# A change to a kernel

A Trainium2 kernel in raw Bass. Each change is traced through the code before it is run; then its result is given, and at the end why.

## The inputs

From the reference program:

~~~python
D_MODEL = 2048
BATCH = 1
SEQ = 256
DEPTH = 1
N_MIXERS = 2
N_META = 16
CONV_WIDTH = 31
HEAD_DIM = 64
N_HEADS = D_MODEL // HEAD_DIM
N_KV_HEADS = N_HEADS // 8
GROUP = N_HEADS // N_KV_HEADS
WINDOW = 128
BLOCK = 128
N_BUCKETS = 32
MAX_DISTANCE = 128
D_FF = ((8 * D_MODEL + 3 * 256 - 1) // (3 * 256)) * 256
QKV_WIDTH = (N_HEADS + 2 * N_KV_HEADS) * HEAD_DIM
RMS_EPS = 1e-6
LN_EPS = 1e-5
NEG_INF = -1e30
CHUNK = 64
CONV_WIDTH_2 = 1024
CONV_K = 3
SGU_WIDTH = 1024
SGU_HEADS = 8
SGU_HEAD_DIM = SGU_WIDTH // SGU_HEADS
SGU_BLOCK = 128
N_BRANCH = 2
IN_COLS = 3 * CONV_WIDTH_2 + 2 * SGU_WIDTH + N_BRANCH * D_MODEL
N_GROUPS = 4
EXPERTS_PER_GROUP = 4
N_EXPERTS = N_GROUPS * EXPERTS_PER_GROUP
TOP_K_INNER = 2
D_EXPERT = D_MODEL // 4
EPS = 1e-6
_drawn_inputs = setup_inputs
def setup_inputs(seed=0):
    out = dict(first_inputs(seed))
    for name, value in second_inputs(seed + 1).items():
        if name != "x":
            out[name + "_2"] = value
    return out
def setup_inputs(seed=0):
    import zlib
    import numpy as np
    out = dict(_drawn_inputs(seed))
    spreads = {}
    factors = {'norm_ffn_post': 3.191,
     'norm_mix_g_2': 3.529,
     'sgu_ln_g_2': 8.0,
     'sgu_ln_b_2': 29.941,
     'sgu_b_s_2': 6.987,
     'norm_ffn_g_2': 4.716,
     'b_router_group_2': 4.571,
     'b_router_expert_2': 64.0,
     'norm_final_g_2': 7.892}
    for name, (base, spread) in spreads.items():
        noise = np.random.default_rng([zlib.crc32(name.encode()), seed]).standard_normal(out[name].shape)
        drawn = base * np.exp(spread * noise) if base else spread * noise
        out[name] = jnp.asarray(drawn.astype(out[name].dtype))
    for name, factor in factors.items():
        out[name] = (out[name] * factor).astype(out[name].dtype)
    return out
~~~

## The kernel

This version passes the check below. Parts that the changes do not touch are left out, as marked.

~~~python
from contextlib import ExitStack, contextmanager
import concourse.bass as bass
from concourse import mybir
ALU = mybir.AluOpType
ACT = mybir.ActivationFunctionType
AX_X = mybir.AxisListType.X
F32 = mybir.dt.float32
F32R = mybir.dt.float32r
BF16 = mybir.dt.bfloat16
I32 = mybir.dt.int32
P = 128
PANEL = 2048
RING = 4
SLOTS = 6
BANK = 512
ds = bass.ds
class Tally:
    def __init__(self, sem):
        self.sem, self.base, self.k = sem, 0, 0
    def mark(self, instruction):
        instruction.then_inc(self.sem, 1)
        self.k += 1
    def wait(self, eng, back=0):
        eng.wait_ge(self.sem, self.base + (self.k - back))
@contextmanager
def rounds(eng, count, *counted):
    before = [t.k for t, _ in counted]
# ... lines 28 to 42 left out
):
    D = x.shape[2]
    T = x.shape[1]
# ... lines 46 to 48 left out
    TOK = T // P
    NC = D // BANK
# ... lines 51 to 55 left out
    CW = conv_w_2.shape[2]
    CT = CW // P
    SW = sgu_ln_g_2.shape[1]
# ... lines 59 to 65 left out
    ET = DE // P
# ... lines 67 to 69 left out
    assert T == 2 * P and D == PANEL and SW == HEADS * P and SBLK == P and PAD >= 0 and CW == SW
    A = 0
    B = A + 2 * KT
    C = B + KT
    DN = C + 2 * FT
    ZV = DN + FT
    CH = ZV + 8
    BG = CH + 2 * CT
    U = BG + CT
    GT = U + CT
    UP = GT + 2 * KT
    G = UP + 2 * CT
    MOE = G + KT
# ... lines 83 to 89 stand in the diff
    F_END = F_UP + 4 * CT
    ctx = ExitStack()
    with ctx:
        arena_at = -(-nc.sbuf_base // 32) * 32
        def sb(name, shape, dt=F32):
            return ctx.enter_context(nc.sbuf_tensor(name, shape, dt))
        def sem(name):
            return ctx.enter_context(nc.semaphore(name))
        BIG = FT * T
        big = sb("big", [P, BIG])
        MR = 2 * KT * P + 2 * D + 2 * P + 2 * P + 2 * 2 * ET * P
        moe_r = nc.alloc_sbuf_tensor_at("moe_r", [P, MR], F32R, offset=arena_at)
        moe_f = nc.alloc_sbuf_tensor_at("moe_f", [P, BIG - MR], F32, offset=arena_at + 4 * MR)
        raw = sb("raw", [P, RING, PANEL])
        whi = sb("whi", [P, 2, PANEL], F32R)
        wlo = sb("wlo", [P, 2, PANEL], F32R)
        xT = sb("xT", [P, KT * 2 * TM], F32R)
        h = sb("h", [P, TOK, D])
        tmp = sb("tmp", [P, TOK, D])
        gB = sb("gB", [P, D])
# ... lines 110 to 112 left out
        ones = sb("ones", [P, P])
# ... lines 114 to 120 left out
        zrow = sb("zrow", [1, BANK], BF16)
        ps = ctx.enter_context(nc.psum_tensor("ps", [P, 8, BANK], F32))
# ... lines 123 to 130 left out
        cv = big[:, conv_at:conv_at + KT * T].rearrange("p (k c) -> p k c", k=KT)
# ... lines 132 to 143 left out
        xs = wk[:, 2 * T:5 * T].rearrange("p (s c) -> p s c", s=3)
        sg = wk[:, 5 * T:7 * T].rearrange("p (s c) -> p s c", s=2)
        sgA = wk[:, 0:2 * TM].rearrange("p (s c) -> p s c", s=2)
        meanb, rstdb = wk[:, 0:T], wk[:, T:2 * T]
# ... lines 148 to 153 left out
        osq = [tmp[:, 1, 2 * DE:2 * DE + BANK], tmp[:, 1, 2 * DE + BANK:2 * DE + 2 * BANK], wk[:, BANK:2 * BANK], wk[:, 2 * BANK:3 * BANK]]
        INFO, INFOS = 96, 100
        S_at = 2 * KT * P + 2 * D
        Sel = moe_r[:, S_at:S_at + 2 * P].rearrange("p (t c) -> p t c", t=TOK)
        hT_at = S_at + 4 * P
        hT, hT_last = (moe_r[:, hT_at + b * 2 * ET * P:hT_at + (b + 1) * 2 * ET * P].rearrange("p (o k c) -> p o k c", o=2, k=ET)
                       for b in range(2))
        iota = moe_f[:, 0:P]
        tok_rows = tmp[:, 0, :]
        gsl = tmp[:, 1, 0:DE]
        hid = tmp[:, 1, DE:2 * DE]
        V_PRE, V_BIN, V_BDW, V_LG, V_LB, V_FPRE, V_MIX2 = 0, 16, 48, 64, 80, 96, 112
        V_DW = P
        V_CW2 = 5 * P
        V_FG2 = V_CW2 + 3 * CT
# ... lines 169 to 175 stand in the diff
        negK = big[:, sq_at + 2 * T:sq_at + 3 * T]
        assert sq_at + 3 * T <= BIG
# ... lines 178 to 183 stand in the diff
        RS2, BIAS2 = 52, 54
        rsB = (tmp[:, 0, 0:T], big[:, pext_at + 2 * (T + 2):pext_at + 2 * (T + 2) + T])
        rs_d = tmp[:, 1, 0:T].rearrange("p (t c) -> p t c", t=TOK)
        assert pext_at + 2 * (T + 2) + T <= BIG
        usq_scr = big[:, 0:8 * BANK].rearrange("p (b c) -> p b c", b=8)
        x_d = tmp[:, 0, 0:T].rearrange("p (t c) -> p t c", t=TOK)
        meta_d = tmp[0:META, 0, T:T + META]
        FIRST_ROWS, FIRST_TURN = (4, 5, 6, 7), (3, 1, 2, 4)
        OHG = TOK * (GROUPS + EXPERTS) + 2 + 2 * 4 * TOK
        GATE = OHG + 4 * 4 * TOK
        assert MOE % RING == 0 and (3 * ET) % SLOTS == 0 and JOB % SLOTS == 0
        def expert_raw(s):
            return raw[:, s % SLOTS, :] if s % SLOTS < RING else more_raw[:, s % SLOTS - RING, :]
        def expert_whi(s):
            return whi[:, s % 3, :] if s % 3 < 2 else third[:, 0, :]
# ... lines 199 to 203 left out
        hi_ready = sem("hi_ready")
        lo_pool = sem("lo_pool")
        lo_ready = sem("lo_ready")
        mm_done = sem("mm_done")
# ... lines 208 to 214 left out
        gain_in = sem("gain_in")
# ... lines 216 to 220 left out
        ws_ready = sem("ws_ready")
# ... lines 222 to 233 left out
        pe_taps = sem("pe_taps")
        prod_ready = sem("prod_ready")
        pool_conv = sem("pool_conv")
        shift_sum = sem("shift_sum")
        shift_ready = sem("shift_ready")
        recentred = sem("recentred")
        biasK_ready = sem("biasK_ready")
        biasK_read = sem("biasK_read")
        sq_ready = sem("sq_ready")
        prod_added = sem("prod_added")
        acc_clear = sem("acc_clear")
        sq_added = sem("sq_added")
        last_prod = sem("last_prod")
        last_pool = sem("last_pool")
# ... lines 248 to 253 stand in the diff
        open_done = sem("open_done")
        act_hi = sem("act_hi")
        act_lo = sem("act_lo")
        tok_done = sem("tok_done")
        post_done = sem("post_done")
        feat_half = sem("feat_half")
        feat_free = sem("feat_free")
        sig_c = sem("sig_c")
        hid_ready = sem("hid_ready")
        vsq = sem("vsq")
        varg = sem("varg")
# ... lines 265 to 336 left out
        dve_own = sem("dve_own")
# ... lines 338 to 343 left out
        def _(sp):
            def panel(n, s, src, rows, first=False):
                slot = s % RING
                if not first:
                    if isinstance(n, int) and n + s - RING < B:
                        sp.wait_ge(lo_pool, n + s - RING + 1)
                    else:
                        sp.wait_ge(lo_ready, n + (s - RING - B + 1))
                dst = raw[:, slot, :].rearrange("p (k c) -> p k c", c=rows)
                sp.dma_start(dst, src).then_inc(raw_in[slot], 16)
# ... lines 354 to 374 left out
            with sp.Fori(1, B // 4) as r:
                n = r * 4
                for s in range(4):
# ... lines 378 to 381 left out
                    sp.dma_start(dst, columns(w_in, n * (P // 2) + (g * D + m * P))).then_inc(raw_in[slot], 16)
# ... lines 383 to 400 left out
            with sp.Fori(0, (8) // 4) as r:
                j = r * 4
                for s in range(4):
                    src = w_in_2[0, ds((j + s) * (2 * P), 2 * P), 3 * CW + SW:3 * CW + 2 * SW]
# ... lines 405 to 425 left out
            def expert_panel(n, s, src, width, first=False):
                if first and s < RING:
                    sp.wait_ge(lo_ready, n + (s - RING - B + 1))
                elif first and s < SLOTS:
                    sp.wait_ge(mm_done, G)
                else:
                    sp.wait_ge(lo_ready, n + (s - SLOTS - B + 1))
                sp.dma_start(expert_raw(s).rearrange("p (k c) -> p k c", c=width), src).then_inc(raw_in[s % SLOTS], 16)
            def expert_in(w, n, s0, e, first=False):
                for q in range(4):
                    src = w[ds(e * D + q * (ET * P), ET * P), :].rearrange("(a p k) f -> p a (k f)", a=1, p=P)
# ... lines 437 to 460 left out
        def _(pool):
            own = Tally(pool_own)
            own.mark(pool.memset(ident[:, :], 0.0))
            pool.memset(ones[:, :], 1.0).then_inc(ones_ready, 1)
            pool.memset(zrow[:, :], 0.0).then_inc(ones_ready, 1)
            own.wait(pool)
# ... lines 467 to 472 left out
            def panel_lo(g, s):
                pool.wait_ge(hi_ready, g * 4 + (s + 1))
                pool.tensor_tensor(wlo[:, s % 2, :], raw[:, s, :], whi[:, s % 2, :], ALU.subtract).then_inc(lo_pool, 1)
# ... lines 476 to 481 left out
            def join_prods(g, back):
                pool.wait_ge(prod_ready, g * 4 + (4 - 4 * back))
                pool.tensor_tensor(prods[0], prods[0], prods[1], ALU.add).then_inc(prod_added, 1)
            def add_prod(g, back):
                pool.wait_ge(conv_done, g * 2 + (2 - 2 * back))
                pool.wait_ge(prod_added, g + (1 - back))
                x = pair_of(g, back)
                pool.tensor_tensor(x, x, pair3(prods[0]), ALU.add).then_inc(pool_conv, 1)
            def recentre(p):
# ... lines 491 to 493 left out
                pool.tensor_tensor(x, x, negK.rearrange("p (a c) -> p a c", a=1).to_broadcast([P, 2, T]), ALU.add).then_inc(recentred, 1)
            def add_sq(g, back):
# ... lines 496 to 500 left out
                pool.tensor_tensor(sq_acc, sq_acc, sq_buf, ALU.add).then_inc(sq_added, 1)
# ... lines 502 to 509 left out
            pool.dma_start(gB[:, :], conv_b_out.to_broadcast([P, D])).then_inc(gain_in, 16)
# ... lines 511 to 525 left out
            with pool.Fori(4, PAIRS) as g:
                panel_lo(g, 0)
                join_prods(g, 2)
                panel_lo(g, 1)
                add_prod(g, 2)
                panel_lo(g, 2)
                add_sq(g, 3)
                panel_lo(g, 3)
            def join_last(i):
                pool.wait_ge(last_prod, 2 * i + 2)
                if i > 1:
                    pool.wait_ge(last_pool, i - 1)
                pool.tensor_tensor(last_prods[0], last_prods[0], last_prods[i], ALU.add).then_inc(last_pool, 1)
            join_prods(PAIRS, 2)
            add_sq(PAIRS, 3)
# ... lines 541 to 551 stand in the diff
                pool.wait_ge(hi_ready, n + s + 1)
                pool.tensor_tensor(wlo[:, s, :], raw[:, s, :], whi[:, s, :], ALU.subtract).then_inc(lo_pool, 1)
            lo(C, 0, 8)
            lo(C, 1, 8)
            pool.wait_ge(post_done, 8)
            pool.dma_start(gB[:, :], norm_ffn_post.to_broadcast([P, D])).then_inc(gain_in, 16)
            lo(ZV, 0, 16)
            lo(ZV, 1, 16)
            pool.wait_ge(post_done, 16)
            pool.dma_start(gB[:, 0:SW], sgu_ln_g_2.to_broadcast([P, SW])).then_inc(gain_in, 16)
            pool.dma_start(gB[:, SW:2 * SW], sgu_ln_b_2.to_broadcast([P, SW])).then_inc(gain_in, 16)
            pool.wait_ge(v_ready, 2)
            pool.dma_start(gB[:, :], norm_ffn_g_2.to_broadcast([P, D])).then_inc(gain_in, 16)
# ... lines 565 to 571 left out
            own.wait(pool)
            pool.affine_select(out=wsT[:, 0, :], in_=wsT[:, 0, :], compare_op=ALU.is_gt, fill=0.0, base=0,
                               pattern=[[1, P]], channel_multiplier=-1).then_inc(tri_ready, 1)
            pool.wait_ge(mm_done, G)
            pool.iota(iota.bitcast(I32), pattern=[[1, P]], base=1, channel_multiplier=0).then_inc(tri_ready, 1)
            pool.iota(sti[:, 3:3 + TOK], pattern=[[-P, TOK]], base=2 * T, channel_multiplier=-1).then_inc(tri_ready, 1)
            for s in range(2):
                pool.wait_ge(add_done, 16 + NC * (s + 1))
                pool.dma_start(h_rows[s * P:(s + 1) * P, :], h[:, s, :]).then_inc(rows_saved, 16)
                pool.wait_ge(hi_ready, MOE + s + 1)
                pool.tensor_tensor(wlo[:, s, :], raw[:, s, :], whi[:, s, :], ALU.subtract).then_inc(lo_pool, 1)
            pool.wait_ge(gath_done, NC)
            pool.dma_start(gF, norm_final_g_2.rearrange("(a d) -> a d", a=1).to_broadcast([P, D])).then_inc(final_in, 16)
# ... lines 585 to 605 left out
        def _(a):
            own = Tally(act_own)
            fn = nc.scalar.activation
            def hi(n, s):
                if not (isinstance(n, int) and n + s < 2):
                    a.wait_ge(mm_done, n + (s - 1))
                a.wait_ge(raw_in[s % RING], n * 4 + (16 * (s // RING) + 16))
                fn(whi[:, s % 2, :], raw[:, s % RING, :], ACT.Copy).then_inc(hi_ready, 1)
            def expert_hi(n, s, r):
                if isinstance(n, int) and n == MOE and s == 2:
                    a.wait_ge(gath_done, NC)
                else:
                    a.wait_ge(whi_used, n + (s - 2 - MOE))
                    a.wait_ge(lo_ready, n + (s - 2 - B))
                a.wait_ge(raw_in[s % SLOTS], expert_landed(s, r))
                fn(expert_whi(s), expert_raw(s), ACT.Copy).then_inc(hi_ready, 1)
            def root(src, dst, scale, eps):
                fn(dst, src, ACT.Sqrt, bias=eps, scale=scale).then_inc(root_ready, 1)
# ... lines 624 to 628 left out
            a.dma_start(gB[0:META, :], meta_tokens).then_inc(meta_in, 16)
# ... lines 630 to 642 left out
            for k in range(KT):
# ... lines 644 to 648 left out
                fn(xTA[:, k, 0:TM], ps[:, k % 4, 0:TM], ACT.Copy,
                   scale=vcol[:, V_PRE + k:V_PRE + k + 1]).then_inc(xhi_ready, 1)
# ... lines 651 to 673 left out
            def pair_bias(g):
                if isinstance(g, int) and g == 2:
                    a.wait_ge(shift_sum, 1)
                    fn(negK, ps[:, 0, 0:T], ACT.Copy, scale=-1.0 / (2 * P)).then_inc(shift_ready, 1)
                    a.wait_ge(shift_ready, 1)
                else:
                    a.wait_ge(biasK_read, g - 2)
                for m in range(2):
                    fn(biasK[:, m, :], negK, ACT.Identity, bias=vcol[:, ds(g * 2 + (V_BDW + m), 1)]).then_inc(biasK_ready, 1)
            def a_group(g, tasks=()):
                for s in range(4):
# ... lines 685 to 688 left out
                    if s % 2:
                        fn(sgA[:, m, :], ps[:, 4 + s, 0:TM], ACT.Sigmoid,
                           bias=vcol[:, ds(g * 2 + (V_BIN + KT + m), 1)]).then_inc(sig_a, 1)
# ... lines 692 to 695 left out
            def diagonals(first, count):
                for i in range(first, first + count):
                    m, q = divmod(i, PE_LAST)
                    fn(diag[:, i, :], ident[:, :], ACT.Copy,
                       scale=tap_col(PAIRS, 1, m, TAPS - PE_LAST + q)).then_inc(diag_ready, 1)
# ... lines 701 to 722 left out
            pair_sq(PAIRS, 3)
            for i in range(POOL_LAST):
                if i == 3:
                    a.wait_ge(pool_conv, PAIRS - 1)
                if i == 1:
                    a.wait_ge(ws_turned, 1)
                    for b in range(2):
                        fn(wsT[:, 4 * b:4 * b + 4, :].rearrange("p h i -> p (h i)"), ps[:, 4 + b, :], ACT.Copy).then_inc(ws_ready, 1)
                for m in range(2):
                    a.wait_ge(glu_done, PAIRS * 2 + m + 1)
                    fn(last_prods[i][:, m * T:(m + 1) * T], pair_u(PAIRS, 1, m, DVE_LAST + i), ACT.Copy,
# ... lines 734 to 739 stand in the diff
                a.wait_ge(conv_done, 2 * PAIRS - 1 + m)
                fn(sq_buf[:, m * T:(m + 1) * T], cv[:, 2 * PAIRS - 2 + m, :], ACT.Square).then_inc(sq_ready, 1)
            a.wait_ge(ln_var, 1)
            root(rstdb, rstdb, 1.0, st[:, LN_EPS_AT:LN_EPS_AT + 1])
            fn(st[:, WARM + 4:WARM + 5], st[:, EPS_AT:EPS_AT + 1], ACT.Sigmoid)
            def silu_tile(j, s):
                a.wait_ge(z_ready, j + (s + 1))
                a.wait_ge(u_ready, j + (s - 1 + 2))
                fn(sg[:, s % 2, :], xs[:, s % 2, :], ACT.Sigmoid).then_inc(zs_ready, 1)
            def split_act(src, step, s, panel, ready=None):
                if ready is not None:
                    a.wait_ge(ready[0], ready[1])
                if panel is not None:
                    a.wait_ge(mm_done, panel - 1)
                fn(act[:, s % 2, 0, :], src, ACT.Copy).then_inc(act_hi, 1)
            def tile_of(v, j, s):
# ... lines 756 to 764 stand in the diff
                for s in range(4):
                    if not (last and s >= 2):
                        hi(j + B, s + 2)
                    if not (last and s >= 2):
                        split_act(xs[:, s % 2, :], S_B, s, None, (u_ready, j + (s + 3 + 2)))
                    if not last:
                        silu_tile(j, s + 4)
            with a.Fori(0, (KT - 4) // 4) as r:
                j = r * 4
                b_group(j)
            b_group(KT - 4, last=True)
            def post(q, n):
                warm(q)
                for b in range(TOK * NC):
                    if b < TOK * NC - 1:
                        a.wait_ge(tok_done, 7 * q + b + 1)
                    else:
                        a.wait_ge(mm_done, n)
# ... lines 783 to 789 left out
            def row_squares(q, t):
                a.wait_ge(add_done, 8 * q + NC * (t + 1))
                fn(tmp[:, t, :], h[:, t, :], ACT.Square, accum_out=st[:, SS + t:SS + t + 1]).then_inc(ssq_ready, 1)
# ... lines 793 to 796 left out
            def pre(ssq_at, added):
                for t in range(TOK):
                    a.wait_ge(add_done, added - 4 * (TOK - 1 - t))
                    fn(tmp[:, t, :], h[:, t, :], ACT.Square, accum_out=st[:, SS + t:SS + t + 1]).then_inc(ssq_ready, 1)
                    a.wait_ge(ssq_ready, ssq_at + t + 1)
                    root(st[:, SS + t:SS + t + 1], st[:, RT + t:RT + t + 1], 1.0 / D, st[:, EPS_AT:EPS_AT + 1])
            def turn(count, gain, bank, n, panels):
                for k in range(KT):
# ... lines 805 to 808 left out
                    fn(xT5[:, k, 0:T], ps[:, b, k % 2 * T:k % 2 * T + T], ACT.Copy,
                       scale=vcol[:, gain + k:gain + k + 1]).then_inc(xhi_ready, 1)
# ... lines 811 to 816 left out
            def half(f, s, bank):
                a.wait_ge(feat_free, f + (s + 4 - 1))
                fn(t1[:, s % 2, :], ps[:, bank, T:2 * T], ACT.Copy).then_inc(feat_half, 1)
            def c_group(g, first=False):
                for s in range(4):
                    a.wait_ge(mm_done, g * 4 + (C + s + 1))
# ... lines 823 to 825 left out
                    if s % 2:
                        a.wait_ge(feat_free, g * 4 + (F_C + s + 4))
                        a.wait_ge(hid_ready, g * 2 + (s // 2 + 2 - 1))
                        fn(sg[:, s // 2, :], xs[:, s // 2, :], ACT.Sigmoid).then_inc(sig_c, 1)
# ... lines 830 to 835 left out
            def rows(n0, src, step, count, ready):
# ... lines 837 to 841 left out
                a.wait_ge(ready[0], ready[1])
# ... lines 843 to 858 left out
            def v_sigmoids(bs):
                for b in bs:
                    a.wait_ge(varg, b + 1)
                    fn(vscr[:, b * BANK:(b + 1) * BANK], vscr[:, b * BANK:(b + 1) * BANK], ACT.Sigmoid).then_inc(vsig, 1)
            def halves(n0, f0, j, first=False):
                for s in range(4):
                    a.wait_ge(mm_done, j + (n0 + s + 1))
# ... lines 866 to 877 left out
            with a.Fori(0, (CT) // 4) as r:
                j = r * 4
                for s in range(4):
                    f = F_E + U - CH
                    a.wait_ge(mm_done, j + (U + s + 1))
# ... lines 883 to 885 left out
                    fn(sg[:, s % 2, :], xs[:, s % 2, :], ACT.Square).then_inc(usq, 1)
                    a.wait_ge(uarg, j + (s + 1))
                    fn(sg[:, s % 2, :], sg[:, s % 2, :], ACT.Sigmoid).then_inc(usig, 1)
            a.sem_inc(gate_ready, 2)
            def gt_group(j, m, last=False):
                for s in range(4):
                    f = F_E + GT - CH
                    a.wait_ge(mm_done, j + (GT + s + 1))
# ... lines 894 to 897 left out
                    fn(tile_of(tiles, j, s), xs[:, s % 2, :], ACT.Sigmoid).then_inc(gate_ready, 1)
# ... lines 899 to 1046 left out
            def job(jb, more=True):
                n = jb * JOB + MOE
                rj = jb * (JOB // SLOTS)
                for s in range(2):
                    a.wait_ge(mm_done, n + (s - 2))
                    a.wait_ge(raw_in[s], expert_landed(s, rj))
                    fn(whi[:, s, :], expert_raw(s), ACT.Copy).then_inc(hi_ready, 1)
# ... lines 1054 to 1069 left out
            for c in range(2):
                a.wait_ge(z_gained, c + 1)
                fn(orow[:, c * BANK:(c + 1) * BANK], tok_rows[:, c * BANK:(c + 1) * BANK], ACT.Copy, scale=st[:, RS:RS + 1]).then_inc(o_done, 1)
        @block.vector
        def _(v):
            own = Tally(dve_own)
            V = nc.vector
            def lo(n, s):
                v.wait_ge(hi_ready, n + (s + 1))
                V.tensor_tensor(wlo[:, s % 2, :], raw[:, s % RING, :], whi[:, s % 2, :], ALU.subtract).then_inc(lo_ready, 1)
            def expert_lo(n, s):
                v.wait_ge(mm_done, n + (s - 2))
                v.wait_ge(hi_ready, n + (s + 1))
                V.tensor_tensor(expert_wlo(s), expert_raw(s), expert_whi(s), ALU.subtract).then_inc(lo_ready, 1)
# ... lines 1084 to 1094 left out
            V.tensor_tensor(tmp[0:META, 1, :], gB[0:META, :], gB[0:META, :], ALU.mult).then_inc(meta_sq, 1)
            v.wait_ge(meta_sq, 1)
            V.reduce_sum(st[0:META, SS + 2:SS + 3], tmp[0:META, 1, :], AX_X).then_inc(meta_sq, 1)
# ... lines 1098 to 1100 left out
            V.reciprocal(st[:, RS:RS + 3], st[:, RT:RT + 3]).then_inc(scale_ready, 1)
# ... lines 1102 to 1105 left out
            for k in range(KT):
                v.wait_ge(xhi_ready, k + 1)
                V.scalar_tensor_tensor(out=xTA[:, k, TM:2 * TM], in0=ps[:, k % 4, 0:TM],
                                       scalar=vcol[:, V_PRE + k:V_PRE + k + 1], in1=xTA[:, k, 0:TM],
                                       op0=ALU.mult, op1=ALU.subtract).then_inc(xlo_ready, 1)
# ... lines 1111 to 1115 left out
            def glu(g, m):
                v.wait_ge(sig_a, g * 2 + (m + 1))
                V.scalar_tensor_tensor(out=uext[:, ds(g * 2 + m, 1), PAD:EXT].rearrange("p a c -> p (a c)"),
                                       in0=ps[:, 4 + 2 * m, 0:TM], scalar=vcol[:, ds(g * 2 + (V_BIN + m), 1)],
                                       in1=sgA[:, m, :], op0=ALU.add, op1=ALU.mult).then_inc(glu_done, 1)
            def conv_pair(g, b, taps, shifted=True, last=False):
                dsts = [cv[:, ds(g * 2 + (2 * b + m), 1), :].rearrange("p a c -> p (a c)") for m in range(2)]
                accs = [ps[:, 1, m * T:(m + 1) * T] for m in range(2)]
                for tap in range(taps):
                    if tap == TAPS // 2 and not last:
                        glu(g + (b + 1), 0)
                    for m in range(2):
                        src = uext[:, ds(g * 2 + (2 * b + m), 1), tap:tap + T].rearrange("p a c -> p (a c)")
                        w = vcol[:, ds(g * 2 + (2 * b + V_DW + tap * KT + m), 1)]
                        if tap == 0:
                            if not (isinstance(g, int) and g + b == 0):
                                v.wait_ge(conv_done, g * 2 + (2 * b + m - 1))
                            v.wait_ge(glu_done, g * 2 + (2 * b + m + 1 + 2))
                            if shifted:
                                v.wait_ge(biasK_ready, g * 2 + (2 * b - 4 + 2))
                                ins = V.scalar_tensor_tensor(out=accs[m], in0=src, scalar=w, in1=biasK[:, m, :], op0=ALU.mult, op1=ALU.add)
                            else:
                                ins = V.tensor_scalar(accs[m], src, w, vcol[:, ds(g * 2 + (2 * b + V_BDW + m), 1)], ALU.mult, ALU.add)
                        else:
                            final = tap == taps - 1 and not last
                            own.wait(v, 0 if final and m else 1)
                            if final:
                                V.scalar_tensor_tensor(out=dsts[m], in0=src, scalar=w, in1=accs[m], op0=ALU.mult, op1=ALU.add).then_inc(conv_done, 1)
                                continue
                            ins = V.scalar_tensor_tensor(out=accs[m], in0=src, scalar=w, in1=accs[m], op0=ALU.mult, op1=ALU.add)
                        own.mark(ins)
                    if tap == 2 and shifted:
                        v.sem_inc(biasK_read, 1)
                if not last:
# ... lines 1150 to 1162 stand in the diff
            conv_pair(0, 1, TAPS - 2, shifted=False)
# ... lines 1164 to 1175 stand in the diff
                if not (isinstance(j, int) and j + s < 2):
                    v.wait_ge(act_lo, j + (s - 1))
                own.mark(V.tensor_tensor(t, tile_of(cv, j, s), meanb, ALU.subtract))
            def norm_tile(j, s, centred=False):
                t = xs[:, s % 2, :]
                if not centred:
                    norm_mean(j, s)
                own.wait(v)
                own.mark(V.tensor_tensor(t, t, rstdb, ALU.mult))
                own.wait(v)
                gcol = vcol[:, ds(j + (V_LG + s), 1)]
                bcol = vcol[:, ds(j + (V_LB + s), 1)]
                V.tensor_scalar(t, t, gcol, bcol, ALU.mult, ALU.add).then_inc(z_ready, 1)
# ... lines 1189 to 1197 stand in the diff
                V.tensor_tensor(t, t, sg[:, s % 2, :], ALU.mult).then_inc(u_ready, 1)
# ... lines 1199 to 1209 stand in the diff
                norm_tile(0, s)
                silu_tile(0, s)
            def b_group(j, last=False):
                for s in range(4):
                    if not (last and s >= 2):
                        split_act(xs[:, s % 2, :], s, j + (S_B + s + 3))
                    if not last:
                        norm_tile(j, s + 4)
                    if not (last and s >= 2):
                        lo(j + B, s + 2)
                    if not last:
                        silu_tile(j, s + 4)
            v.wait_ge(ws_ready, 2)
            V.memset(wsT[HALF:P, :, 0:HALF], 0.0).then_inc(ws_ready, 1)
# ... lines 1224 to 1226 left out
            def post(q, gain):
                def gained(b):
                    v.wait_ge(ssq_ready, 2 + 10 * q + b + 1)
                    t, c = divmod(b, NC)
                    V.tensor_tensor(tmp[:, t, c * BANK:(c + 1) * BANK], ps[:, b, :],
                                    gB[:, c * BANK:(c + 1) * BANK], ALU.mult).then_inc(post_done, 1)
                def added(t):
                    v.wait_ge(root_ready, 2 + 4 * q + t + 1)
                    own.mark(V.reciprocal(st[:, RS + t:RS + t + 1], st[:, RT + t:RT + t + 1]))
                    own.wait(v)
                    v.wait_ge(post_done, 8 * q + NC * (t + 1))
                    for c in range(NC):
                        hc = h[:, t, c * BANK:(c + 1) * BANK]
                        V.scalar_tensor_tensor(out=hc, in0=tmp[:, t, c * BANK:(c + 1) * BANK], scalar=st[:, RS + t:RS + t + 1],
                                               in1=hc, op0=ALU.mult, op1=ALU.add).then_inc(add_done, 1)
                v.wait_ge(gain_in, gain)
# ... lines 1243 to 1252 left out
            def row_scales(q):
                for t in range(TOK):
                    v.wait_ge(root_ready, 2 + 4 * q + 2 + t + 1)
                    V.reciprocal(st[:, RS2 + t:RS2 + t + 1], st[:, RT + t:RT + t + 1]).then_inc(rs_ready, 1)
# ... lines 1257 to 1262 left out
            def pool_lo(count):
                v.wait_ge(lo_pool, count)
                v.sem_inc(lo_ready, 1)
# ... lines 1266 to 1268 left out
            def pre(ssq_at, root_at, gain=None):
                for t in range(TOK):
# ... lines 1271 to 1273 left out
                    own.wait(v)
                    if gain is None:
                        V.tensor_scalar(tmp[:, t, :], h[:, t, :], st[:, RS + t:RS + t + 1], None, ALU.mult).then_inc(xn_ready, 1)
                    else:
                        v.wait_ge(gain_in, gain)
                        V.scalar_tensor_tensor(out=tmp[:, t, :], in0=h[:, t, :], scalar=st[:, RS + t:RS + t + 1],
                                               in1=gB[:, :], op0=ALU.mult, op1=ALU.mult).then_inc(xn_ready, 1)
            def turn(count, gain, bank):
                for k in range(KT):
                    v.wait_ge(xhi_ready, KT * count + k + 1 + (k + 1) % 2)
                    b = bank + k // 2 % 4
                    V.scalar_tensor_tensor(out=xT5[:, k, T:2 * T], in0=ps[:, b, k % 2 * T:k % 2 * T + T],
                                           scalar=vcol[:, gain + k:gain + k + 1], in1=xT5[:, k, 0:T],
                                           op0=ALU.mult, op1=ALU.subtract).then_inc(xlo_ready, 1)
# ... lines 1288 to 1298 left out
            own.wait(v)
            def joined(f, s, bank, dst, scaled=None):
                v.wait_ge(feat_half, f + (s + 1))
                ins = V.tensor_tensor(dst, ps[:, bank, 0:T], t1[:, s % 2, :], ALU.add)
                if scaled is not None:
                    own.mark(ins)
                    own.wait(v)
                    ins = V.tensor_tensor(dst, dst, rsB[scaled], ALU.mult)
                ins.then_inc(feat_free, 1)
            def c_group(g, first=False):
                for s in range(4):
# ... lines 1310 to 1314 left out
                    if s % 2:
                        v.wait_ge(sig_c, g * 2 + (s // 2 + 1))
                        own.mark(V.tensor_tensor(sg[:, s // 2, :], sg[:, s // 2, :], xs[:, s // 2, :], ALU.mult))
                        own.wait(v)
                        v.wait_ge(feat_free, g * 4 + (F_C + s + 5))
                        V.tensor_tensor(tile_of(tiles, g * 2, s // 2), sg[:, s // 2, :], xs[:, 2, :], ALU.mult).then_inc(hid_ready, 1)
# ... lines 1321 to 1779 left out
            def job(jb, more=True):
# ... lines 1781 to 1783 left out
                v.wait_ge(mm_done, n)
# ... lines 1785 to 1798 left out
            for c in range(NC):
                if c < NC - 1:
                    v.wait_ge(y_full, jobs * (NC - 1) + c + 1)
                else:
                    v.wait_ge(mm_done, jobs * JOB + MOE)
# ... lines 1804 to 1814 left out
        def _(pe):
# ... lines 1816 to 1832 left out
            def lo_products(slot):
# ... lines 1834 to 1837 left out
                i.then_inc(mm_done, 1)
            LAG = 4
            pe.wait_ge(vec_ready, 1)
            for k in range(KT):
# ... lines 1842 to 1850 left out
                if k == LAG:
                    pe.wait_ge(hi_ready, 1)
                if k >= LAG:
                    hi_products(k - LAG, 0)
            pe.wait_ge(hi_ready, 2)
# ... lines 1856 to 1874 left out
            OPEN_W = 16
            def open_bank(bank, width=OPEN_W):
                return mm(ps[:, bank, 0:width], zrow[:, 0:P], zrow[:, 0:width], start=True, stop=True)
            def a_group(g, first=False, between=None):
                for s in range(2 if first else 0, 4):
# ... lines 1880 to 1882 left out
                    pe.wait_ge(hi_ready, g * 4 + (s + 1))
# ... lines 1884 to 1889 left out
                    i.then_inc(mm_done, 1)
# ... lines 1891 to 1900 left out
            with pe.Fori(3, PAIRS) as g:
                a_group(g)
            pe.wait_ge(ws_in, 16)
            pe.wait_ge(glu_done, 2 * PAIRS + 1)
            for hd in range(HEADS):
                t = tr(ps[:, 4 + hd // 4, (hd % 4) * P:(hd % 4 + 1) * P], wst[:, hd, :], ident[:, :])
            t.then_inc(ws_turned, 1)
            def last_taps(m):
                pe.wait_ge(glu_done, 2 * PAIRS + m + 1)
                for q in range(PE_LAST):
                    tap = TAPS - PE_LAST + q
                    pe.wait_ge(diag_ready, m * PE_LAST + q + 1)
                    i = mm(ps[:, 2, m * T:(m + 1) * T], diag[:, m * PE_LAST + q, :], uext[:, 2 * PAIRS - 2 + m, tap:tap + T],
                           start=(q == 0), stop=(q == PE_LAST - 1))
                i.then_inc(pe_taps, 1)
            def bias_bank(bank):
# ... lines 1917 to 1926 stand in the diff
                for m in range(2):
                    column_sum(0, cv[:, 2 * p + m, :])
# ... lines 1929 to 1951 stand in the diff
                def all_banks(part, w):
                    for t in range(TOK):
                        for c in range(NC):
                            i = mm(ps[:, t * NC + c, :], act[:, s % 2, part, t * P:(t + 1) * P],
                                   w[:, s % 2, c * BANK:(c + 1) * BANK], start=False, stop=True, skip_group_check=True)
                    return i
                all_banks(0, whi)
                pe.wait_ge(act_lo, step)
                all_banks(1, whi)
                pe.wait_ge(lo_ready, n + (s + 1 - B))
                all_banks(0, wlo).then_inc(mm_done, 1)
            def last_row_pair(n, step, between=None):
                def part(s, o, w, t, chunks):
                    for c in chunks:
                        i = mm(ps[:, t * NC + c, :], act[:, s % 2, o, t * P:(t + 1) * P],
                               w[:, s % 2, c * BANK:(c + 1) * BANK], start=False, stop=True, skip_group_check=True)
                    return i
                for s in (2, 3):
                    pe.wait_ge(hi_ready, n + (s + 1))
                    pe.wait_ge(act_hi, step + s + 1)
                    part(s, 0, whi, 0, range(NC))
                    pe.wait_ge(act_lo, step + s + 1)
                    part(s, 1, whi, 0, range(NC))
                    pe.wait_ge(lo_ready, n + (s + 1 - B))
# ... lines 1976 to 1979 left out
                for c in range(NC):
                    for s in (2, 3):
# ... lines 1982 to 1984 left out
                        if s == 2 and c == NC - 1:
                            i.then_inc(mm_done, 1)
                    i.then_inc(mm_done if c == NC - 1 else tok_done, 1)
                    if between:
                        between(c)
            def first_row_panel(n, step, free):
                pe.wait_ge(hi_ready, n + 1)
                pe.wait_ge(act_hi, step)
                pe.wait_ge(act_lo, step)
                for t in range(TOK):
                    if t:
                        pe.wait_ge(feat_free, free)
                        for b in range(NC, 2 * NC):
                            open_bank(b)
                    for o, w in ((0, whi), (1, whi), (0, wlo)):
                        if w is wlo and t == 0:
                            pe.wait_ge(lo_ready, n + 1 - B)
                        for c in range(NC):
                            i = mm(ps[:, t * NC + c, :], act[:, 0, o, t * P:(t + 1) * P],
                                   w[:, 0, c * BANK:(c + 1) * BANK], start=False, stop=True, skip_group_check=True)
                i.then_inc(mm_done, 1)
# ... lines 2006 to 2014 stand in the diff
                for s in range(2):
                    row_panel(n0 + count - 4, s, step + count - 4 + s + 1)
                last_row_pair(n0 + count - 4, step + count - 4, between)
            row_stage(B, S_B, KT)
            def turn_rows_of(q, i, bank, halves=range(TOK)):
                for t in halves:
                    pe.wait_ge(add_done, 8 * q + NC * t + (NC if t == 0 else i // 2 + 1))
                    for k in range(2):
                        at = (2 * i + k) * P
                        ins = tr(ps[:, bank + i % 4, k * T + t * P:k * T + (t + 1) * P], h[:, t, at:at + P], ident[:, :])
                if 1 in halves:
                    ins.then_inc(turned, 2)
            def keep_clock(count, n):
                pe.wait_ge(post_done, 8 * count - 4)
                for _ in range(n):
# ... lines 2030 to 2039 left out
            def feature_panel(n, s, f, bank, k0=0, count=KT, part=0, width=P, arrival=None, both=both_halves, high=high_half):
                pe.wait_ge(feat_free, f)
                if part == 0:
                    pe.wait_ge(hi_ready, n + (s + 1))
# ... lines 2044 to 2050 left out
                if part == 0:
                    pe.wait_ge(lo_ready, n + (s + 1 - B))
# ... lines 2053 to 2057 left out
            def feature_stage(n0, f0, count, first=0):
                for s in range(first, first and 4):
                    feature_panel(n0, s, f0 + s + 1, 4 + s).then_inc(mm_done, 1)
                    if s == first:
                        scale_rows(1, 0)
                with pe.Fori(1 if first else 0, (count) // 4) as r:
                    j = r * 4
                    for s in range(4):
                        feature_panel(j + n0, s, j + (f0 + s + 1), 4 + s).then_inc(mm_done, 1)
# ... lines 2067 to 2076 left out
            pe.wait_ge(hi_ready, C + 1)
# ... lines 2078 to 2082 left out
            pe.wait_ge(hi_ready, C + 2)
# ... lines 2084 to 2087 left out
            for s in range(2):
# ... lines 2089 to 2094 left out
                i.then_inc(mm_done, 1)
# ... lines 2096 to 2105 left out
            for q in range(8):
# ... lines 2107 to 2120 left out
                pe.wait_ge(hi_ready, ZV + q + 1)
# ... lines 2122 to 2129 left out
                else:
                    pe.wait_ge(lo_ready, ZV + q + 1 - B)
                banks(0, wlo).then_inc(mm_done, 1)
# ... lines 2133 to 2138 left out
            pe.wait_ge(ws_ready, 3)
# ... lines 2140 to 2400 left out
~~~

## The check

Each version is built for the chip and then run in the instruction-level simulator with its race detector on. The run must end, and the outputs must be finite and agree with the reference within bounds. A version can fail by a data race, a semaphore race, a deadlock, NaN or inf, wrong values, a read of memory that it has not written, or a refusal by the build. The simulator fills memory that was never written with NaN and refuses most reads of bytes that still belong to an earlier tile. The race detector takes semaphore waits and drains, with what follows from them, as order. Queue order serves between TensorE's matmuls and transposes, except in the row-tile case below; on another engine it does not order a compute instruction's write after an earlier compute instruction's read, whatever the distance. It also counts as data races, when nothing orders them, two engines on one PSUM bank and 32-partition quadrant, reads included; two matmuls from different row tiles of one tiling mode into one bank and quadrant; and two Pool instructions in which different Q7 cores both read or both write the same 16 partitions, the cores being counted from each operand's start partition. A wait on an engine's compute instruction covers its earlier compute instructions. Most reads of SBUF or PSUM bytes last written under another tensor's name are refused, padding included.

## Change 1, to the kernel above

~~~diff
--- before.py
+++ after.py
@@ -83,7 +83,7 @@
     JOB = 3 * PER * ET
     S_B, S_D, S_G = 0, KT, KT + FT
     PAIRS = KT // 2
-    POOL_LAST, PE_LAST = 5, 9
+    POOL_LAST, PE_LAST = 6, 9
     DVE_LAST = TAPS - POOL_LAST - PE_LAST
     F_C, F_E = 0, 2 * FT
     F_UP = F_E + (UP - CH)
@@ -169,7 +169,7 @@
         vcol = vT[:, :, :].rearrange("p r c -> p (r c)")
         diag = tmp[:, :, :].rearrange("p t (k c) -> p (t k) c", c=P)
         sq_acc = tmp[:, 1, 3 * BANK:4 * BANK]
-        assert 2 * PE_LAST * P <= D + 2 * BANK
+        assert 2 * PE_LAST * P <= D + BANK
         biasK = ps[:, 0, 0:2 * T].rearrange("p (m c) -> p m c", m=2)
         sq_at = stage_at + 6 * P + HEADS * P
         sq_buf = big[:, sq_at:sq_at + 2 * T]
@@ -178,6 +178,7 @@
         wst_flat = big[:, stage_at + 6 * P:stage_at + 6 * P + HEADS * P]
         prods = [wk[:, 2 * TM:2 * TM + 2 * T], wk[:, 2 * TM + 2 * T:2 * TM + 4 * T]]
         last_prods = [big[:, stage_at:stage_at + 2 * T], wst_flat[:, 0:2 * T], wst_flat[:, 2 * T:4 * T]] + prods
+        last_prods += [tmp[:, 1, BANK:2 * BANK], tmp[:, 1, 2 * BANK:3 * BANK]]
         assert 2 * TM + 4 * T <= 7 * T
         SSQ, SS, RT, RS, MV, BN, SLOTW = 0, 8, 12, 16, 20, 24, 48
         EPS_AT, LN_EPS_AT, WARM = 88, 89, 90
@@ -248,6 +249,14 @@
         ln_var = sem("ln_var")
         conv_done = sem("conv_done")
         sums_done = sem("sums_done")
+        mean_sum = sem("mean_sum")
+        banks_open = sem("banks_open")
+        bias_set = sem("bias_set")
+        z_half = sem("z_half")
+        sig_half = sem("sig_half")
+        u_half = sem("u_half")
+        hi_half = sem("hi_half")
+        lo_half = sem("lo_half")
         z_ready = sem("z_ready")
         zs_ready = sem("zs_ready")
         u_ready = sem("u_ready")
@@ -541,11 +550,12 @@
             add_prod(PAIRS, 2)
             join_last(1)
             add_sq(PAIRS, 2)
-            for i in range(2, POOL_LAST):
+            for i in range(2, POOL_LAST + 1):
                 join_last(i)
             pool.wait_ge(hi_ready, B + 1)
             pool.tensor_tensor(wlo[:, 0, :], raw[:, 0, :], whi[:, 0, :], ALU.subtract).then_inc(lo_ready, 1)
             pool.wait_ge(open_done, 1)
+            pool.wait_ge(bias_set, 4)
             pool.dma_start(gB[:, :], norm_mix_post.to_broadcast([P, D])).then_inc(gain_in, 16)
             def lo(n, s, added):
                 pool.wait_ge(add_done, added)
@@ -734,6 +744,13 @@
                        scale=tap_col(PAIRS, 1, m, DVE_LAST + i)).then_inc(last_prod, 1)
                 if i == 2:
                     pair_sq(PAIRS, 2)
+            a.wait_ge(pe_taps, 2)
+            fn(last_prods[POOL_LAST], ps[:, 2, 0:2 * T], ACT.Copy).then_inc(last_prod, 2)
+            a.wait_ge(gain_in, 16)
+            a.wait_ge(banks_open, 1)
+            for bank in (6, 4, 5, 0):
+                c = bank % NC
+                fn(ps[:, bank, :], gB[:, c * BANK:(c + 1) * BANK], ACT.Copy).then_inc(bias_set, 1)
             warm(3)
             a.wait_ge(sq_added, PAIRS - 1)
             for m in range(2):
@@ -756,9 +773,17 @@
                 if isinstance(j, int):
                     return v[:, j + s, :]
                 return v[:, ds(j + s, 1), :].rearrange("p a c -> p (a c)")
-            for s in range(2):
-                silu_tile(0, s)
-                split_act(xs[:, s, :], S_B, s, B + s, (u_ready, s + 1 + 2))
+            a.wait_ge(z_half, 1)
+            fn(sg[:, 0, 0:P], xs[:, 0, 0:P], ACT.Sigmoid).then_inc(sig_half, 1)
+            a.wait_ge(u_half, 1)
+            a.wait_ge(mm_done, B - 1)
+            fn(act[:, 0, 0, 0:P], xs[:, 0, 0:P], ACT.Copy).then_inc(hi_half, 1)
+            a.wait_ge(z_ready, 1)
+            fn(sg[:, 0, P:T], xs[:, 0, P:T], ACT.Sigmoid).then_inc(zs_ready, 1)
+            silu_tile(0, 1)
+            a.wait_ge(u_ready, 1 + 2)
+            fn(act[:, 0, 0, P:T], xs[:, 0, P:T], ACT.Copy).then_inc(act_hi, 1)
+            split_act(xs[:, 1, :], S_B, 1, B + 1, (u_ready, 2 + 2))
             for s in (2, 3):
                 silu_tile(0, s)
             def b_group(j, last=False):
@@ -1150,13 +1175,9 @@
                     glu(g + (b + 1), 1)
                 else:
                     own.wait(v)
-                    v.wait_ge(last_pool, POOL_LAST - 1)
+                    v.wait_ge(last_pool, POOL_LAST)
                     for m in range(2):
-                        own.mark(V.tensor_tensor(dsts[m], accs[m], last_prods[0][:, m * T:(m + 1) * T], ALU.add))
-                    for m in range(2):
-                        own.wait(v, 1 - m)
-                        v.wait_ge(pe_taps, 2)
-                        V.tensor_tensor(dsts[m], dsts[m], ps[:, 2, m * T:(m + 1) * T], ALU.add).then_inc(conv_done, 1)
+                        V.tensor_tensor(dsts[m], accs[m], last_prods[0][:, m * T:(m + 1) * T], ALU.add).then_inc(conv_done, 1)
             glu(0, 0)
             glu(0, 1)
             conv_pair(0, 0, TAPS - 2, shifted=False)
@@ -1164,12 +1185,13 @@
             with rounds(v, PAIRS - 3, (own, 2 * (TAPS - 3))) as g:
                 conv_pair(g, 2, TAPS - 2)
             conv_pair(0, PAIRS - 1, DVE_LAST, last=True)
-            v.wait_ge(sums_done, 1)
+            v.wait_ge(mean_sum, 1)
             own.mark(V.tensor_scalar(meanb, ps[:, 7, 0:T], 1.0 / D, None, ALU.mult))
             own.wait(v)
             own.mark(V.tensor_tensor(xs[:, 2, :], meanb, meanb, ALU.mult))
             own.wait(v)
-            V.scalar_tensor_tensor(out=rstdb, in0=ps[:, 7, T:2 * T], scalar=1.0 / D, in1=xs[:, 2, :],
+            v.wait_ge(sums_done, 1)
+            V.scalar_tensor_tensor(out=rstdb, in0=ps[:, 3, T:2 * T], scalar=1.0 / D, in1=xs[:, 2, :],
                                    op0=ALU.mult, op1=ALU.subtract).then_inc(ln_var, 1)
             def norm_mean(j, s):
                 t = xs[:, s % 2, :]
@@ -1189,9 +1211,24 @@
             norm_mean(0, 0)
             norm_mean(0, 1)
             v.wait_ge(root_ready, 2)
-            own.mark(V.reciprocal(rstdb, rstdb))
-            own.wait(v)
             v.sem_inc(u_ready, 2)
+            xs_half = [xs[:, 0, t * P:(t + 1) * P] for t in range(TOK)]
+            rstd_half = [rstdb[:, t * P:(t + 1) * P] for t in range(TOK)]
+            def half_inverse(t):
+                own.mark(V.reciprocal(rstd_half[t], rstd_half[t]))
+            def half_norm(t, ready):
+                own.wait(v)
+                own.mark(V.tensor_tensor(xs_half[t], xs_half[t], rstd_half[t], ALU.mult))
+                own.wait(v)
+                V.tensor_scalar(xs_half[t], xs_half[t], vcol[:, V_LG:V_LG + 1], vcol[:, V_LB:V_LB + 1], ALU.mult, ALU.add).then_inc(ready, 1)
+            half_inverse(0)
+            half_norm(0, z_half)
+            half_inverse(1)
+            v.wait_ge(sig_half, 1)
+            V.tensor_tensor(xs_half[0], xs_half[0], sg[:, 0, 0:P], ALU.mult).then_inc(u_half, 1)
+            half_norm(1, z_ready)
+            v.wait_ge(hi_half, 1)
+            V.tensor_tensor(act[:, 0, 1, 0:P], xs_half[0], act[:, 0, 0, 0:P], ALU.subtract).then_inc(lo_half, 1)
             def silu_tile(j, s):
                 v.wait_ge(zs_ready, j + (s + 1))
                 t = xs[:, s % 2, :]
@@ -1199,11 +1236,13 @@
             def split_act(src, s, count):
                 v.wait_ge(act_hi, count)
                 V.tensor_tensor(act[:, s % 2, 1, :], src, act[:, s % 2, 0, :], ALU.subtract).then_inc(act_lo, 1)
-            for s in range(2):
-                norm_tile(0, s, centred=True)
-            for s in range(2):
-                silu_tile(0, s)
-                split_act(xs[:, s, :], s, S_B + s + 1)
+            norm_tile(0, 1, centred=True)
+            v.wait_ge(zs_ready, 1)
+            V.tensor_tensor(xs_half[1], xs_half[1], sg[:, 0, P:T], ALU.mult).then_inc(u_ready, 1)
+            silu_tile(0, 1)
+            v.wait_ge(act_hi, S_B + 1)
+            V.tensor_tensor(act[:, 0, 1, P:T], xs_half[1], act[:, 0, 0, P:T], ALU.subtract).then_inc(act_lo, 1)
+            split_act(xs[:, 1, :], 1, S_B + 2)
             v.wait_ge(lo_ready, 1)
             lo(B, 1)
             for s in (2, 3):
@@ -1917,10 +1956,17 @@
                 c = bank % NC
                 return mm(ps[:, bank, :], ident[:, :], gB[:, c * BANK:(c + 1) * BANK], start=True, stop=True)
             def column_sum(half, src):
-                return mm(ps[:, 7, half * T:(half + 1) * T], ones[:, :], src, start=False, stop=True, skip_group_check=True)
+                return mm(ps[:, 3 if half else 7, half * T:(half + 1) * T], ones[:, :], src, start=False, stop=True, skip_group_check=True)
             last_taps(0)
             last_taps(1)
             open_bank(7)
+            open_bank(3)
+            open_bank(6, BANK)
+            pe.wait_ge(ws_ready, 2)
+            open_bank(4, BANK)
+            open_bank(5, BANK)
+            pe.wait_ge(biasK_read, PAIRS - 2)
+            open_bank(0, BANK).then_inc(banks_open, 1)
             pe.wait_ge(recentred, 2)
             for p in range(PAIRS - 1):
                 pe.wait_ge(pool_conv, p + 1)
@@ -1929,23 +1975,36 @@
             pe.wait_ge(sq_added, PAIRS - 1)
             for m in range(2):
                 column_sum(1, sq_acc[:, m * T:(m + 1) * T])
-            pe.wait_ge(gain_in, 16)
-            bias_bank(6)
             for m in range(2):
                 pe.wait_ge(conv_done, 2 * PAIRS - 1 + m)
-                column_sum(0, cv[:, 2 * PAIRS - 2 + m, :])
+                i = column_sum(0, cv[:, 2 * PAIRS - 2 + m, :])
+            i.then_inc(mean_sum, 1)
             for m in range(2):
                 pe.wait_ge(sq_ready, PAIRS + m)
                 i = column_sum(1, sq_buf[:, m * T:(m + 1) * T])
             i.then_inc(sums_done, 1)
-            pe.wait_ge(ws_ready, 2)
-            pe.wait_ge(biasK_read, PAIRS - 2)
-            for bank in (1, 2, 3, 4, 5, 0):
-                bias_bank(bank)
+            pe.wait_ge(gain_in, 16)
+            bias_bank(1)
+            pe.wait_ge(last_prod, 2 * POOL_LAST + 2)
+            bias_bank(2)
             pe.wait_ge(ln_var, 1)
-            bias_bank(7).then_inc(open_done, 1)
-            for _ in range(1):
-                mm(ps[:, 7, :], zrow[:, 0:P], zrow[:, :], start=False, stop=True, skip_group_check=True)
+            bias_bank(7)
+            bias_bank(3).then_inc(open_done, 1)
+            def split_row_panel():
+                pe.wait_ge(hi_ready, B + 1)
+                pe.wait_ge(bias_set, 4)
+                for t in range(TOK):
+                    for o, w in ((0, whi), (1, whi), (0, wlo)):
+                        if w is wlo:
+                            pe.wait_ge(lo_ready, 1)
+                        elif t == 0:
+                            pe.wait_ge(lo_half if o else hi_half, 1)
+                        else:
+                            pe.wait_ge(act_lo if o else act_hi, S_B + 1)
+                        for c in range(NC):
+                            i = mm(ps[:, t * NC + c, :], act[:, 0, o, t * P:(t + 1) * P],
+                                   w[:, 0, c * BANK:(c + 1) * BANK], start=False, stop=True, skip_group_check=True)
+                i.then_inc(mm_done, 1)
             def row_panel(n, s, step):
                 pe.wait_ge(hi_ready, n + (s + 1))
                 pe.wait_ge(act_hi, step)
@@ -2006,9 +2065,11 @@
             def row_stage(n0, step, count, between=None, free=None):
                 if free is not None:
                     first_row_panel(n0, step + 1, free)
-                    for s in range(1, 4):
-                        row_panel(n0, s, step + s + 1)
-                with pe.Fori(0 if free is None else 1, (count - 4) // 4) as r:
+                else:
+                    split_row_panel()
+                for s in range(1, 4):
+                    row_panel(n0, s, step + s + 1)
+                with pe.Fori(1, (count - 4) // 4) as r:
                     j = r * 4
                     for s in range(4):
                         row_panel(j + n0, s, j + (step + s + 1))
~~~

### Trace

1. The diff, hunk by hunk.
- `POOL_LAST` 5 to 6; `DVE_LAST` drops by one.
- The `diag` assert tightens to `D + BANK`.
- `last_prods` gains `tmp[:, 1, 512:1024]` and `tmp[:, 1, 1024:1536]` (indices 5, 6).
- Eight new semaphores.
- Pool: `join_last` runs to i = 6; the `gB` reload also waits `bias_set >= 4`.
- ACT: copies PSUM bank 2 into `last_prods[6]`, writes `gB` into banks 6, 4, 5, 0.
- ACT: tile 0 is split into halves `0:P` and `P:T`.
- DVE: the last pair waits `last_pool >= 6`; the `pe_taps` add is removed.
- DVE: the mean waits `mean_sum`; the variance reads bank 3.
- DVE: half-wise reciprocal, norm and split of tile 0.
- PE: square sums go to bank 3; banks 3, 6, 4, 5, 0 are opened early; `bias_bank` remains for 1, 2, 7, 3; `split_row_panel` is new.
- `row_stage`: panels 0 to 3 are always peeled, and the loop starts at 1.

2. Do the new `tmp` slices overlap `diag` or `sq_acc`? T = 256, KT = 16, PAIRS = 8. `diag` holds 18 tiles of 128, flat 0:2304; the assert gives 2304 <= 2560. Index 5 is flat 2560:3072, index 6 is 3072:3584, `sq_acc` is 3584:4096. The ranges are disjoint and stay under the name `tmp`. ACT writes both before Pool reads them. The older assert reserved only flat 3072:3584; any other tenant of 2560:3584 would stand in left-out lines.

3. Counts on `last_prod` and `last_pool`. The ACT loop i = 0..5 gives 12, and the bank 2 copy adds 2, giving 14. `join_last(5)` waits 12, `join_last(6)` waits 14 and `last_pool >= 5`; PE waits `2 * POOL_LAST + 2` = 14. The step of 2 skips 13, which no wait names. `last_pool` reaches 6 after i = 1..6, which DVE waits for. Taps: with 31, DVE takes 0..15, ACT 16..21, PE 22..30. Every tap is covered once.

4. Bank 2. The copy waits `pe_taps >= 2`; DVE no longer reads the bank; `bias_bank(2)` waits `last_prod >= 14`. The second `start=True` group clears bits only, so both halves stay readable. The bank is ordered.

5. The hoisted opens of banks 3 and 6. `last_taps(0)` waits `glu_done >= 17`, `last_taps(1)` waits 18. With the offset of 2 in `conv_pair`, 18 is the last `glu`, which reads bank 6 and follows the last sigmoid on bank 7. Banks 6 and 7 are free. Bank 3 was last read in the opening turn at lines 649 and 1108, before any `glu` on DVE; other users would be in left-out lines.

6. Banks 4 and 5. `ws_ready >= 2` covers both ACT copies out of banks 4 and 5, and the third increment comes from DVE only after its own wait for 2. That closes it.

7. Bank 0. `open_bank(0, BANK)` overwrites `biasK`, after `biasK_read >= 6`. Shifted pairs are the five `rounds` trips and the last pair: six increments. The increment is `v.sem_inc(biasK_read, 1)` after tap 2, a sequencer instruction, which the Trainium skill, page "PSUM — Partial Sum Buffer", says does not signal completion. The order comes from the waits before it. At tap 1, `own.wait(v, 1)` for m = 0 waits the tap 0, m = 0 mark, and for m = 1 the tap 0, m = 1 mark. Both `biasK` reads are complete before the increment. PE can block here only on DVE's taps 0..2, which need `conv_done`, `glu_done` and `biasK_ready`, none raised by later PE work.

8. Is the ACT seed kept? The same page warns that ScalarE writes leave the written-bits alone, and a later matmul without the start flag adds only where the bit is set. `open_bank(b, BANK)` writes 128 partitions by 512 columns, so every bit in banks 6, 4, 5, 0 is set. ACT writes fp32 after `banks_open >= 1`, carried by the last open; matmuls complete in order. No start-flagged matmul touches these banks before `split_row_panel`, which waits `bias_set >= 4`. The seed is accumulated onto. Chunks: 6 to c = 2, 4 to 0, 5 to 1, 0 to 0, as in `bias_bank`.

9. `gB`. ACT reads after `gain_in >= 16`. Pool reloads after `open_done` and `bias_set >= 4`, so both readers are covered and the increment to 32 follows both waits for 16.

10. Banks 3 and 7. `open_bank(3)` clears the bits and writes columns 0:16; the first `column_sum(1, ...)` overwrites 256:512, later ones add. DVE reads bank 7 after `mean_sum`, while PE writes bank 3, then bank 1. `bias_bank(1)` has lost its `biasK_read` wait, but PE has passed `conv_done >= 16`, raised by the DVE add that last reads `accs` in bank 1. `bias_bank(7)` and `bias_bank(3)` wait `ln_var`, which covers both DVE reads.

11. Can DVE's new early write of `meanb` race? `meanb` is `wk[:, 0:256]` over `sgA`, last read by `glu` on DVE. With TM = 272 assumed (its definition is left out), `prods` span 544:1568 and `xs[:, 2, :]` is 1024:1280. Pool's reads of `prods` in `join_last(3)` and `(4)` are covered by `last_pool >= 6`. `add_prod(PAIRS, 2)` reads `prods[0]` earlier on Pool and falls under the same wait. `glu` on pair 7 precedes marks that `own.wait(v)` awaited.

12. The removed waits. Dropping `pe_taps` on DVE is replaced by the chain copy, `join_last(6)`, `last_pool`. The `own.wait(v)` before the adds covers the taps.

13. The DVE halves. `half_norm(0)` waits the reciprocal and both `norm_mean` marks. `half_inverse(1)` is awaited by `half_norm(1)`. The silu product on half 0 follows `sig_half`, which follows `z_half`. The lo subtract follows `hi_half`, which follows `u_half`. `norm_tile(0, 1, centred=True)` reads all of `rstdb` after `own.wait(v)`. Totals stay: `z_ready` 1, 2; `zs_ready` 1, 2; `u_ready` 3, 4; `act_hi` and `act_lo` 1, 2.

14. Cycle check. ACT: sigmoid half 0, copy half 0 (needs `u_half`), sigmoid half 1 (`z_ready` 1), `silu_tile(0, 1)` (`z_ready` 2, `u_ready` 2), copy (`u_ready` 3). DVE raises `z_ready` 2 after `hi_half` and before waiting `zs_ready` 1. Each wait is fed from earlier. ACT's `banks_open` wait precedes the squares PE needs, and PE opens before needing them.

15. Reuse at tile 2. `norm_mean(0, 2)` waits `act_lo >= 1`, which covers the `lo_half` subtract and, through `act_hi` 1, both ACT copies. ACT's `silu_tile(0, 2)` waits `u_ready >= 3`, covering both reads of `sg[:, 0]`. `act[:, 0]` is next written after a `mm_done` wait in left-out lines 762 to 767 of the ACT group.

16. `row_stage`. For count 16: panel 0, panels 1..3, `Fori(1, 3)` gives 4..11, then 12..15. `split_row_panel` hard-codes B, so it fits only if the other calls pass `free`; those calls are left out. It waits `lo_ready >= 1`, equal to `n + s + 1 - B`.

17. Forecast. No printed line leaves an access unordered or a count short. The riskiest new access is ACT's write into banks 6, 4, 5, 0 as an accumulation seed, closed by `open_bank(0, BANK).then_inc(banks_open, 1)` and `pe.wait_ge(bias_set, 4)`. Residual risk lies in the left-out `row_stage` calls and other users of bank 3 and `tmp`. The version is expected to pass.

Verdict before the run: it passes the check (chance of passing: 77 in 100).

### Result

The version passed the check. It also gave the right result on a Trainium2 chip.

## Why change 1 passed

A near version failed with a data race:

~~~text
PsumBankConflict: PSUM bank conflict (core 0): DVE READ(ps) and the earlier PE WRITE(ps) both use PSUM bank 7, partitions 0-31, and nothing orders them: the earlier instruction is PE instruction #1698 and engine DVE is only synchronized with PE instructions through #1696.
Prior Instruction I-9280 :  PE Matmult wait:S[sq_ready]>=9 out=[dt.float32@ps_set+3840:[[4096, 128], [1, 256]]] in=[dt.float32@big_set+10752:[[11264, 128], [1, 256]], dt.float32@ones_set:[[128, 128], [1, 128]]] start_tensor_calc=False stop_tensor_calc=True tile_size=(128, 128) tile_position=(0, 0)  update:S[sums_done]++1
[cut]
~~~

From that version to this one:

~~~diff
--- before.py
+++ after.py
@@ -556,4 +556,5 @@
             pool.tensor_tensor(wlo[:, 0, :], raw[:, 0, :], whi[:, 0, :], ALU.subtract).then_inc(lo_ready, 1)
             pool.wait_ge(open_done, 1)
+            pool.wait_ge(bias_set, 4)
             pool.dma_start(gB[:, :], norm_mix_post.to_broadcast([P, D])).then_inc(gain_in, 16)
             def lo(n, s, added):
@@ -748,5 +749,5 @@
             a.wait_ge(gain_in, 16)
             a.wait_ge(banks_open, 1)
-            for bank in (3, 6, 4, 5, 0):
+            for bank in (6, 4, 5, 0):
                 c = bank % NC
                 fn(ps[:, bank, :], gB[:, c * BANK:(c + 1) * BANK], ACT.Copy).then_inc(bias_set, 1)
@@ -1191,5 +1192,5 @@
             own.wait(v)
             v.wait_ge(sums_done, 1)
-            V.scalar_tensor_tensor(out=rstdb, in0=ps[:, 7, T:2 * T], scalar=1.0 / D, in1=xs[:, 2, :],
+            V.scalar_tensor_tensor(out=rstdb, in0=ps[:, 3, T:2 * T], scalar=1.0 / D, in1=xs[:, 2, :],
                                    op0=ALU.mult, op1=ALU.subtract).then_inc(ln_var, 1)
             def norm_mean(j, s):
@@ -1956,9 +1957,9 @@
                 return mm(ps[:, bank, :], ident[:, :], gB[:, c * BANK:(c + 1) * BANK], start=True, stop=True)
             def column_sum(half, src):
-                return mm(ps[:, 7, half * T:(half + 1) * T], ones[:, :], src, start=False, stop=True, skip_group_check=True)
+                return mm(ps[:, 3 if half else 7, half * T:(half + 1) * T], ones[:, :], src, start=False, stop=True, skip_group_check=True)
             last_taps(0)
             last_taps(1)
             open_bank(7)
-            open_bank(3, BANK)
+            open_bank(3)
             open_bank(6, BANK)
             pe.wait_ge(ws_ready, 2)
@@ -1988,8 +1989,9 @@
             bias_bank(2)
             pe.wait_ge(ln_var, 1)
-            bias_bank(7).then_inc(open_done, 1)
+            bias_bank(7)
+            bias_bank(3).then_inc(open_done, 1)
             def split_row_panel():
                 pe.wait_ge(hi_ready, B + 1)
-                pe.wait_ge(bias_set, 5)
+                pe.wait_ge(bias_set, 4)
                 for t in range(TOK):
                     for o, w in ((0, whi), (1, whi), (0, wlo)):
~~~

The easiest place to break was the early read of the mean. The change lets DVE read `ps[:, 7, 0:T]` after `mean_sum >= 1` alone, while PE still has two matmuls to run, the `column_sum(1, sq_buf[...])` pair that ends in `sums_done`. The check counts two engines on one PSUM bank and quadrant as a race, whatever the columns, and the Trainium skill, page "PSUM — Partial Sum Buffer", states the same for the chip.

The line that keeps it right is `ps[:, 3 if half else 7, half * T:(half + 1) * T]`. Bank 7 gets no further PE write until `bias_bank(7)`, which follows `pe.wait_ge(ln_var, 1)`. DVE reads bank 3 only after `sums_done`.

In the near version both sums went to `ps[:, 7, ...]`. The message names I-9280, which waits `sq_ready >= 9` and updates `sums_done`: the last square sum, at offset 3840 = 7 × 512 + 256, bank 7. DVE was synchronized through #1696, the write is #1698: two matmuls later, matching the two `sq_buf` sums after `mean_sum`. The message as shown cuts the DVE reader, but the only DVE read of `ps` between the `mean_sum` wait and the `sums_done` wait, in lines that the two versions share, is `V.tensor_scalar(meanb, ps[:, 7, 0:T], ...)`. In the kernel before the change both sums also shared bank 7, protected by `v.wait_ge(sums_done, 1)` ahead of the mean read.

The trace in hindsight. Step 10 decided it: DVE reads bank 7 after `mean_sum` while PE writes bank 3, then bank 1, and `ln_var` guards `bias_bank(7)` and `bias_bank(3)`. The printed code corrects three remarks. Step 15 calls the wait before `act[:, 0]` is rewritten left out; it is printed, since `b_group` calls `hi(j + B, s + 2)` before `split_act`, and `hi` holds `a.wait_ge(mm_done, n + (s - 1))`. Step 2 says any other tenant of flat 2560:3584 would stand in left-out lines, but printed lines use that part of `tmp` too, such as `tmp[0:META, 1, :]` earlier and the `tmp` writes of `post` later. Step 10 says `bias_bank(1)` has lost its `biasK_read` wait, but that wait only moved ahead of `open_bank(0, BANK)` and still precedes it on PE. Steps that rested on left-out lines or a guess: 2 (other tenants of `tmp`), 3 (31 taps), 5 (other users of bank 3), 11 (TM = 272 assumed) and 16 (later `row_stage` calls passing `free`). The pass settles these doubts for this input. Step 17 named the ACT seed into banks 6, 4, 5, 0 as riskiest; the near version failed on bank 7. The chip run gave right values with that seed.

To carry over. When a PSUM read is moved ahead of an accumulation's last matmul by a new, earlier semaphore, list every PE write issued after that increment and check that none lands in the bank and quadrant being read unless it is ordered after the read, as `bias_bank(7)` is by `pe.wait_ge(ln_var, 1)`; different columns of the same bank and quadrant do not separate them.
